# A change to a kernel

A Trainium2 kernel in raw Bass. Each change is traced through the code before it is run; then its result is given, and at the end why.

## The inputs

From the reference program:

~~~python
D_MODEL = 1024
BATCH = 1
SEQ = 256
DEPTH = 1
DEC_BATCH = 8
DEC_SEQ = 1
PAST_LEN = 2048
PAGE_SIZE = 128
SSD_HEADS = 16
SSD_HEADDIM = 64
SSD_D = SSD_HEADS * SSD_HEADDIM
SSD_GROUPS = 2
D_STATE = 128
CONV_W = 4
CONV_DIM = SSD_D + 2 * SSD_GROUPS * D_STATE
SSD_CHUNK = 64
HG_HEADS = 8
HG_DK = 128
HG_DV = 128
HG_D = HG_HEADS * HG_DV
HG_CHUNK = 32
D_MIX = SSD_D + HG_D
IN_SPLITS = (SSD_D, CONV_DIM, SSD_HEADS, HG_HEADS * HG_DK, HG_HEADS * HG_DK, HG_D, HG_D)
IN_COLS = sum(IN_SPLITS)
N_EGROUPS = 4
EXPERTS_PER_GROUP = 4
N_EXPERTS = N_EGROUPS * EXPERTS_PER_GROUP
EXPERT_FF = 512
TOP_K = 2
PLE_DIM = 256
EPS = 1e-6
kernel_name = 'hybrid_ssd_hgrn2_hmoe_decode_step'
~~~

The reference program's inputs, by name, type and shape:

~~~text
x_prompt: float32 [1, 256, 1024]
x_sample: float32 [8, 1, 1024]
state_ssm: float32 [1, 8, 16, 64, 128]
state_conv: float32 [1, 8, 3, 1536]
state_hgrn: float32 [1, 8, 8, 128, 128]
p_prompt: float32 [1, 1, 256, 256]
p_sample: float32 [1, 8, 1, 256]
norm_mix_w: float32 [1, 1024]
w_in: float32 [1, 1024, 6672]
conv_w: float32 [1, 4, 1536]
conv_b: float32 [1, 1536]
dt_bias: float32 [1, 16]
a_log: float32 [1, 16]
d_skip: float32 [1, 16]
ssd_norm_w: float32 [1, 1024]
lb_logits: float32 [2, 1024]
hg_norm_w: float32 [1, 1024]
w_out: float32 [1, 2048, 1024]
norm_ffn_w: float32 [1, 1024]
w_router_group: float32 [1, 1024, 4]
b_router_group: float32 [1, 4]
w_router_expert: float32 [1, 1024, 16]
b_router_expert: float32 [1, 4, 4]
w_exp_gate: float32 [1, 16, 1024, 512]
w_exp_up: float32 [1, 16, 1024, 512]
w_exp_down: float32 [1, 16, 512, 1024]
norm_ple_w: float32 [1, 1024]
w_ple_gate: float32 [1, 1024, 1024]
w_ple_proj: float32 [1, 256, 1024]
final_norm_w: float32 [1024]
~~~

## The kernel

This version passes the check below. Parts that the changes do not touch are left out, as marked.

~~~python
from contextlib import ExitStack
import concourse.bass as bass
import numpy as np
from concourse import mybir
ALU = mybir.AluOpType
ACT = mybir.ActivationFunctionType
AX = mybir.AxisListType
F32 = mybir.dt.float32
BF16 = mybir.dt.bfloat16
P = 128
D = 1024
NP_, NS = 256, 8
T = NP_ + NS
KT = D // P
# ... lines 15 to 26 left out
TOK = [(0, 128), (128, 128), (256, 8)]
# ... lines 28 to 41 left out
R_CW, R_CB, R_SN, R_HN, R_MIX, R_FFN, R_PLE, R_FIN, R_LB = 0, 48, 60, 68, 76, 84, 92, 100, 108
R_N = 124
def constants():
    i = np.arange(P)
    row, col = i[:, None], i[None, :]
# ... lines 47 to 64 left out
    def add(self, *name):
        self.at[name] = len(self.at)
# ... lines 67 to 79 left out
def make_jobs():
    a, v = JobList(), JobList()
    for ft in range(KT):
# ... lines 83 to 98 left out
    for tt in range(2):
        for half in range(2):
# ... lines 101 to 109 left out
    for tt in range(2):
        for half in range(2):
            a.add("vtok", tt, half)
    for half in range(2):
        a.add("vs", half)
    for h in range(HH):
        for tt in range(2):
# ... lines 117 to 131 left out
    v.add("os", HH - 1)
    for h in range(HH):
        a.add("on", h)
# ... lines 135 to 140 stand in the diff
            a.add("ht", tt, half)
    v.add("cnt")
    for i in range(2):
# ... lines 144 to 146 left out
    for c in range(KT):
        a.add("pp", c)
    for ft in range(KT):
# ... lines 150 to 160 stand in the diff
    ds = bass.ds
    def dram(name, shape):
        return nc.dram_tensor(name, shape, F32, kind="Internal").ap()
    bc_rows = dram("bc_rows", (NS, 2 * G * N))
    v_rows = dram("v_rows", (NS, HH * DV))
# ... lines 166 to 172 left out
    with ctx:
        def sb(name, shape):
            return ctx.enter_context(nc.sbuf_tensor(name, shape, F32))
        def sem(name):
            return ctx.enter_context(nc.semaphore(name))
        K = sb("K", [P, K_N])
        ident = K[:, K_ID:K_ID + P]
        ones = K[:, K_ONES:K_ONES + P]
        eps = K[:, K_EPS:K_EPS + 1]
        xT = sb("xT", [P, KT, T])
        hT = sb("hT", [P, KT, T])
        sq = sb("sq", [P, KT, T])
        prm = sb("prm", [P, R_N + 8])
        rstd = sb("rstd", [P, 2, T])
        arena = sb("arena", [P, ARENA])
        used = [0]
        def carve(*shape, at=None):
            if at is not None:
                used[0] = at
            n = int(np.prod(shape))
            v = arena[:, used[0]:used[0] + n]
            used[0] += n
            assert used[0] <= ARENA, used[0]
            if len(shape) == 1:
                return v
            names = "abcd"[:len(shape)]
            return v.rearrange(f"p ({' '.join(names)}) -> p {' '.join(names)}",
                               **{c: s for c, s in zip(names, shape)})
# ... lines 201 to 235 left out
        QK.append(carve(2, 8, NP_, at=temp))
# ... lines 237 to 268 left out
        wpp = carve(2, D)
        ptok = carve(3, PLE)
        assert used[0] <= slot0 + 12288
        pT = carve(2, T, at=12288)
        gs = carve(2, T)
        ostage = carve(3, D)
        sm = [0]
        def small(*shape):
            n = int(np.prod(shape))
            v = smalls[:, sm[0]:sm[0] + n]
            sm[0] += n
            assert sm[0] <= 900
# ... lines 281 to 298 left out
        DX = small(NS, KT)
        EX = small(NS, KT)
        xds = small(NS, KT)
        yss = small(NS, KT)
# ... lines 303 to 307 left out
        wr = sb("wr", [P, KT, 20])
        rb = sb("rb", [P, 20])
        rt = sb("rt", [P, 3, 20])
        rs = sb("rs", [P, 18, 3, 4])
# ... lines 312 to 317 stand in the diff
        eax = sq[0:NS, 4:8, :].rearrange("p a b -> p (a b)")[:, 0:D]
        bank = [ctx.enter_context(nc.psum_tensor(f"bank{i}", [P, 512], F32)) for i in range(8)]
        a_full, a_took = sem("a_full"), sem("a_took")
        v_full, v_took = sem("v_full"), sem("v_took")
# ... lines 322 to 326 left out
        ld_r = sem("ld_r")
        w_slot = [sem("w_slot0"), sem("w_slot1")]
        sq_done, norm_done = sem("sq_done"), sem("norm_done")
# ... lines 330 to 360 left out
        xg_clear = sem("xg_clear")
        pair_in, acc_ready = sem("pair_in"), sem("acc_ready")
        main, over = ExpertSems(sem, "m"), ExpertSems(sem, "o")
# ... lines 364 to 369 stand in the diff
        def _(eng):
            eng.dma_start(K[:, :], consts).then_inc(ld_k, 16)
            for i, (t0, n) in enumerate(TOK):
                src = ins["x_prompt"][0, t0:t0 + n] if i < 2 else ins["x_sample"][:, 0]
# ... lines 374 to 377 left out
            for g, c in enumerate(starts):
                if g >= 2:
                    eng.wait_ge(a_full, ja["proj", 4 * g - 5] + 1)
                eng.dma_start(W[:, g % 2].rearrange("p (k c) -> p k c", k=KT), w_in[:, :, c:c + 512]
                              ).then_inc(w_slot[g % 2], 16)
            def w_out_group(g):
                if g < 2:
                    eng.wait_ge(a_full, ja["proj", 4 * (11 + g) + 3] + 1)
                else:
                    eng.wait_ge(v_full, jv["mix", 2 * (g - 2) + 1] + 1)
# ... lines 388 to 391 left out
            def weights(m, t, ex, h, p, first):
                for k, (name, slot, full, used_by) in enumerate((
# ... lines 394 to 404 left out
            def ple_weights(done):
                eng.dma_start(ptok[:, 0:2], ins["p_prompt"][0, 0].rearrange("(t p) c -> p t c", p=P)).then_inc(done, 16)
                eng.dma_start(ptok[0:NS, 2], ins["p_sample"][0, :, 0]).then_inc(done, 16)
                eng.dma_start(wpp[:, :], w_pp).then_inc(done, 16)
            eng.wait_ge(v_full, jv["os", HH - 1] + 1)
            eng.wait_ge(a_took, ja["sth", HH - 1] + 1)
# ... lines 411 to 414 left out
            eng.wait_ge(v_full, jv["mix", KT - 1] + 1)
# ... lines 416 to 445 left out
                eng.wait_ge(main.sent[p], 16 * (E // 2))
            for k in range(TOP_K):
                r = pair_rows[k * T:(k + 1) * T]
# ... lines 449 to 455 stand in the diff
        @block.gpsimd
        def _(eng):
            eng.dma_start(dpair[0:KT], ins["d_skip"][0].rearrange("(f h) -> f h", h=2)).then_inc(ld_p, 16)
# ... lines 459 to 462 left out
            eng.dma_start(wr[:, :, 0:4], ins["w_router_group"][0].rearrange("(k p) c -> p k c", p=P)).then_inc(ld_r, 16)
            eng.dma_start(wr[:, :, 4:20], ins["w_router_expert"][0].rearrange("(k p) c -> p k c", p=P)).then_inc(ld_r, 16)
            eng.dma_start(rb[:, 0:4], ins["b_router_group"][0:1].to_broadcast([P, 4])).then_inc(ld_r, 16)
            eng.dma_start(rb[:, 4:20], ins["b_router_expert"][0:1].rearrange("o g e -> o (g e)").to_broadcast([P, E])
                          ).then_inc(ld_r, 16)
# ... lines 468 to 480 left out
            eng.wait_ge(v_took, jv["bcs"] + 1)
# ... lines 482 to 485 left out
            eng.wait_ge(a_took, ja["tail", 2] + 1)
# ... lines 487 to 507 left out
            eng.wait_ge(a_took, ja["st", 1] + 1)
            eng.dma_start(outs[2][0, 0].rearrange("h p n -> (h p) n").rearrange("(f q) n -> q f n", q=P),
                          stage).then_inc(st_out, 16)
            eng.wait_ge(a_took, ja["vs", 1] + 1)
# ... lines 512 to 515 left out
            for b in range(NS):
                s2_store(b)
                if b + 2 < NS:
                    vb_load(b + 2)
                    eng.wait_ge(v_full, jv["os", b] + 1)
                    eng.wait_ge(s2_out[b % 2], 16 * (b // 2 + 1))
                    s2_load(b + 2)
            eng.wait_ge(a_took, ja["sth", HH - 1] + 1)
# ... lines 524 to 531 left out
            eng.wait_ge(v_full, jv["mix", KT - 1] + 1)
# ... lines 533 to 572 left out
        def _(eng):
            mm = nc.tensor.matmul
# ... lines 575 to 577 left out
            def open_a(*name):
                n = ja[name]
                bank_a(n)
                return bank[n % 4]
            def open_v(*name):
                n = jv[name]
                if n >= 4:
                    eng.wait_ge(v_took, n - 3)
                return bank[4 + n % 4]
            def norm_part(k, c):
                ps = open_a("norm", k) if c == 0 else bank[ja["norm", k] % 4]
                eng.wait_ge(sq_done, k * KT + c + 1)
                last = mm(ps[:, 0:T], ones, sq[:, c], start=(c == 0), stop=(c == KT - 1))
                if c == KT - 1:
                    last.then_inc(a_full, 1)
# ... lines 593 to 683 left out
            def diff(h):
# ... lines 685 to 690 left out
                mm(ps[:, NP_:384], AM[:, 1, h], causal, start=True, stop=True, skip_group_check=True).then_inc(a_full, 1)
            def y_head(h):
# ... lines 693 to 699 left out
                if h % 2:
                    last.then_inc(v_full, 1)
# ... lines 702 to 707 left out
            for i in range(2):
# ... lines 709 to 714 left out
                last.then_inc(a_full, 1)
            for tt in range(2):
                for half in range(2):
# ... lines 718 to 721 left out
                    last.then_inc(a_full, 1)
            for half in range(2):
# ... lines 724 to 726 left out
                last.then_inc(a_full, 1)
            def levels(h):
                qk, hl = QK[h // 2 % 2], h % 2
                eng.wait_ge(qk_ready, 16 * (h // 2 + 1))
                for tt in range(2):
                    tk = slice(tt * P, (tt + 1) * P)
                    for b in range(2):
# ... lines 734 to 741 left out
                        last.then_inc(v_full, 1)
                ps = open_v("off", h)
                mm(ps[:, 0:P], qk[:, hl, 7, 0:P], qk[:, hl, 7, P:NP_], start=True, stop=True).then_inc(v_full, 1)
            def decode_out(b):
# ... lines 746 to 749 left out
                last.then_inc(v_full, 1)
            def head_out(h):
# ... lines 752 to 757 left out
                last.then_inc(a_full, 1)
                ps = open_a("o", h)
                eng.wait_ge(at_ready, 2 * (h + 1))
                eng.wait_ge(v_took, jv["off", h] + 1)
                mm(ps[:, 0:NP_], vtok[:, 0, hc], AT[:, hl, 0:NP_], start=True, stop=False, skip_group_check=True)
                mm(ps[:, P:NP_], vtok[:, 1, hc], AT[:, hl, NP_:384], start=False, stop=True, skip_group_check=True
                   ).then_inc(a_full, 1)
                ps = open_a("sth", h)
                eng.wait_ge(a_took, ja["klt", h] + 1)
                for tt in range(2):
                    last = mm(ps[:, 0:DV], klt[:, hl, tt], vtok[:, tt, hc], start=(tt == 0), stop=(tt == 1))
                last.then_inc(a_full, 1)
            for h in range(HH):
# ... lines 771 to 773 left out
                if h == Y_NORM_AT:
                    for g in range(G):
# ... lines 776 to 779 left out
                        last.then_inc(a_full, 1)
# ... lines 781 to 791 left out
            def mix(c, ks):
                g = c // 2
                s = (13 + g) % 2
                if 0 in ks:
# ... lines 796 to 798 left out
                    ps = open_v("mix", c)
                ps = bank[4 + jv["mix", c] % 4]
                w = W[:, s].rearrange("p (k c) -> p k c", k=16)
                for k in ks:
# ... lines 803 to 805 left out
                    last = mm(ps[:, 0:T], w[:, k, (c % 2) * P:(c % 2) * P + P], x, start=(k == 0), stop=(k == 15))
                if 15 in ks:
                    last.then_inc(v_full, 1)
            for c in range(4):
                mix(c, range(KT))
            for h in range(HH):
                ps = open_a("on", h)
                eng.wait_ge(sq_m, 2 + h // 4)
# ... lines 814 to 838 stand in the diff
                c = slice(E * i, E * i + E)
                for k in range(min(i + 1, 3)):
                    last = mm(ps[:, c], ones if k < i else K[:, K_CAUSAL:K_CAUSAL + P], Mt[:, k],
                              start=(k == 0), stop=(k == min(i, 2)))
            last.then_inc(v_full, 1)
            def table(ps, first, turns, ready, used_, done):
                for t in range(first, turns):
                    eng.wait_ge(ready, t + 1)
                    for i in range(3):
                        last = mm(ps[:, RV * (t - first):RV * (t - first + 1)], OH[:, t % OH_SLOTS, i], rv[:, i, t % E], start=(i == 0), stop=(i == 2))
                    last.then_inc(used_ if t < turns - 1 else done, 1)
            table(open_v("tab", 0), 0, TAB0, oh_ready, oh_used, v_full)
            table(open_v("tab", 1), TAB0, E, oh_ready, oh_used, v_full)
            def gate(m, t, h, p, wait=True):
# ... lines 853 to 857 left out
                for k in range(KT):
                    last = mm(bank[p][:, :], xgT[:, p, k], wg[:, k], start=(k == 0), stop=(k == KT - 1))
# ... lines 860 to 927 left out
            eng.wait_ge(a_took, ja["ht", 2, 1] + 1)
            eng.wait_ge(v_took, jv["tab", 1] + 1)
# ... lines 930 to 932 left out
            with eng.If(crowded > P):
                table(bank[4], 0, 2 * E, o_oh_ready, o_oh_used, o_tab)
# ... lines 935 to 938 left out
            for c in range(2):
                ps = open_a("pT", c)
                for i, (t0, n) in enumerate(TOK):
                    last = nc.tensor.transpose(ps[:, t0:t0 + n], ptok[0:n, i, c * P:(c + 1) * P], ident[0:n, 0:n])
                last.then_inc(a_full, 1)
            eng.wait_ge(a_took, ja["pT", 1] + 1)
            for c in range(KT):
                ps = open_a("pp", c)
                for k in range(2):
                    last = mm(ps[:, 0:T], wpp[:, k, c * P:(c + 1) * P], pT[:, k], start=(k == 0), stop=(k == 1))
                last.then_inc(a_full, 1)
            for ft in range(KT):
                ps = open_v("yt", ft)
                eng.wait_ge(acc_ready, 3)
# ... lines 953 to 981 stand in the diff
            def full(*name):
                n = ja[name]
                eng.wait_ge(a_full, n + 1)
                return bank[n % 4]
            for r, name, rows in ((R_CW, "conv_w", 48), (R_CB, "conv_b", 12), (R_SN, "ssd_norm_w", 8),
                                  (R_HN, "hg_norm_w", 8), (R_MIX, "norm_mix_w", 8), (R_FFN, "norm_ffn_w", 8),
                                  (R_PLE, "norm_ple_w", 8)):
# ... lines 989 to 992 left out
            eng.dma_start(prow[R_FIN:R_FIN + 8], ins["final_norm_w"].rearrange("(c p) -> c p", p=P)).then_inc(ld_prm, 16)
            eng.dma_start(prow[R_LB:R_LB + 16], ins["lb_logits"].rearrange("r (c p) -> (r c) p", p=P)).then_inc(ld_prm, 16)
            def root(k):
                activation(rstd[:, 1], full("norm", k)[:, 0:T], ACT.Sqrt, scale=1.0 / D, bias=eps).then_inc(a_took, 1)
            def square(c, sem_, count):
                eng.wait_ge(sem_, count)
                activation(sq[:, c], xT[:, c], ACT.Square).then_inc(sq_done, 1)
            eng.wait_ge(ld_k, 16)
            for ft in range(KT):
                ps = full("xT", ft)[:, 0:T]
                activation(sq[:, ft], ps, ACT.Square).then_inc(sq_done, 1)
                activation(xT[:, ft], ps, ACT.Copy).then_inc(a_took, 1)
# ... lines 1005 to 1021 left out
            activation(dt2, dt1, ACT.Exp, scale=-1.0).then_inc(sp, 1)
# ... lines 1023 to 1025 left out
            activation(ea[0:NS], av[0:NS, 2], ACT.Exp).then_inc(ea_ready, 1)
            for n in range(P_Q, P_Q + 4):
                proj(n)
            activation(btok[:, :, :].rearrange("p a b -> p (a b)"), full("btok")[:, :], ACT.Copy).then_inc(a_took, 1)
            activation(wdec[:, :, :].rearrange("p a b -> p (a b)"), full("w")[:, 0:2 * H], ACT.Exp).then_inc(a_took, 1)
            for i in range(3):
                activation(tail[0:11, i * 512:(i + 1) * 512], full("tail", i)[0:11, :], ACT.Copy).then_inc(a_took, 1)
            def f_gates(h):
                ps = full("proj", P_F + h)[:, 0:T]
                activation(KK[:, h], ps, ACT.Sigmoid, scale=-1.0).then_inc(hg_sig, 1)
                activation(PR[:, P_F + h], ps, ACT.Sigmoid).then_inc(a_took, 1)
            eng.wait_ge(v_full, jv["dts"] + 1)
            for n in range(P_Q + 4, P_V + 4):
# ... lines 1039 to 1050 left out
                for f in range(KT):
                    activation(U1[:, b % 2, f], BCb[b % 4][:, (f // 4) * N:(f // 4 + 1) * N], ACT.Copy,
                               scale=xds[:, b, f:f + 1]).then_inc(u1_ready, 1)
            eng.wait_ge(s1_new, NS * KT)
            for n in range(P_V + 4, P_V + 8):
                proj(n)
            for h in range(H):
                if h >= 4:
                    eng.wait_ge(v_full, jv["y", (h - 4) // 2] + 1)
                activation(EM[:, h % 4], full("diff", h)[:, 0:384], ACT.Exp).then_inc(a_took, 1)
            for i in range(2):
                activation(stage[:, 4 * i:4 * i + 4].rearrange("p a b -> p (a b)"), full("st", i)[:, :],
                           ACT.Copy).then_inc(a_took, 1)
            eng.wait_ge(tail_out, 32)
            eng.wait_ge(bcs_out, 16)
            for tt in range(2):
                for half in range(2):
                    activation(vtok[:, tt, 512 * half:512 * half + 512], full("vtok", tt, half)[:, :],
                               ACT.Copy).then_inc(a_took, 1)
            eng.wait_ge(v_took, jv["y", KT - 1] + 1)
            for half in range(2):
                activation(vss[:, 512 * half:512 * half + 512], full("vs", half)[0:NS, :], ACT.Copy).then_inc(a_took, 1)
            def decode_kv(b):
                eng.wait_ge(vb_in[b % 2], 16 * (b // 2 + 1))
                for h in range(HH):
                    x = vb[:, b % 2, h * DV:(h + 1) * DV]
                    activation(x, x, ACT.Copy, scale=KK[:, h, NP_ + b:NP_ + b + 1]).then_inc(u2_ready, 1)
            def head_take(h):
# ... lines 1079 to 1081 left out
                activation(klt[:, hl].rearrange("p a b -> p (a b)"), full("klt", h)[:, 0:NP_], ACT.Copy).then_inc(a_took, 1)
                activation(PR[:, P_F + h, 0:NP_], full("o", h)[:, 0:NP_], ACT.Copy).then_inc(a_took, 1)
                if h == 0:
                    eng.wait_ge(vs_out, 16)
                activation(stage_h[:, h], full("sth", h)[:, 0:DV], ACT.Copy).then_inc(a_took, 1)
            eng.wait_ge(hg_fk, 2 * HH)
            decode_kv(0)
            for h in range(HH):
                if h == Y_NORM_AT:
# ... lines 1091 to 1095 left out
                    eng.wait_ge(a_took, ja["yn", 1] + 1)
                    activation(rstd[:, :, :], rstd[:, :, :], ACT.Exp, scale=-0.5).then_inc(sd_m, 1)
# ... lines 1098 to 1104 left out
            eng.wait_ge(v_took, jv["os", HH - 1] + 1)
            eng.wait_ge(a_took, ja["sth", HH - 1] + 1)
            for i in range(2):
                activation(osq[:, 4 * i:4 * i + 4], PR[:, P_F + 4 * i:P_F + 4 * i + 4], ACT.Square).then_inc(sq_m, 1)
            for h in range(HH):
                activation(ms[:, h], full("on", h)[:, 0:T], ACT.Ln, scale=1.0 / DV, bias=eps).then_inc(a_took, 1)
            eng.wait_ge(a_took, ja["on", HH - 1] + 1)
            for i in range(2):
                activation(ms[:, 4 * i:4 * i + 4], ms[:, 4 * i:4 * i + 4], ACT.Exp, scale=-0.5).then_inc(sd_m, 1)
# ... lines 1114 to 1116 left out
            def turned_rows(m, t, p):
                for half in range(2):
                    eng.wait_ge(m.x_full, t * 2 + (half + 1))
                    activation(xgT[:, p, 4 * half:4 * half + 4].rearrange("p k c -> p (k c)"), bank[2 + half][:, :],
                               ACT.Copy).then_inc(m.x_took, 1)
            def silu(m, t, p, wait=True):
# ... lines 1123 to 1125 left out
                activation(sil[:, p], bank[p][:, :], ACT.Silu).then_inc(m.g_took, 1)
            def turned_act(m, t, p):
                eng.wait_ge(m.t_full, t + 1)
                activation(actT[:, p].rearrange("p k c -> p (k c)"), bank[p][:, :], ACT.Copy).then_inc(m.t_took, 1)
# ... lines 1130 to 1145 left out
                turned_act(m, n - 1, 1)
            eng.wait_ge(r_in, 1)
            activation(rs[:, 1], rs[:, 0], ACT.Exp).then_inc(r_exp, 1)
            for i, (t0, n) in enumerate(TOK):
# ... lines 1150 to 1158 stand in the diff
            eng.wait_ge(tab_ready, 1)
            crowded = eng.value_load(most[0:1, 0:1], min_val=0, max_val=T)
            with eng.If(crowded > P):
                experts(over, 2 * E)
            for c in range(2):
                activation(pT[:, c], full("pT", c)[:, 0:T], ACT.Copy).then_inc(a_took, 1)
            for c in range(KT):
                activation(ple_in[:, c], full("pp", c)[:, 0:T], ACT.Copy).then_inc(a_took, 1)
            eng.wait_ge(hrow_out, 48)
            for c in range(KT):
# ... lines 1169 to 1184 stand in the diff
            def link(ins_, chain=dve):
                own[chain] += 1
                ins_.then_inc(chain, 1)
                eng.wait_ge(chain, own[chain])
            def full(*name):
                n = jv[name]
                eng.wait_ge(v_full, n + 1)
                return bank[4 + n % 4]
            def took(*name):
                eng.wait_ge(v_took, jv[name] + 1)
            def tt(out, a, b, op=ALU.mult):
                return nc.vector.tensor_tensor(out, a, b, op)
            def ts(out, a, s1, op0, s2=None, op1=None):
                if op1 is None:
                    return nc.vector.tensor_scalar(out, a, s1, None, op0)
                return nc.vector.tensor_scalar(out, a, s1, s2, op0, op1)
            def stt(out, a, s, b, op0, op1):
                return nc.vector.scalar_tensor_tensor(out, a, s, b, op0, op1)
            def col(r):
                return prm[:, r:r + 1]
# ... lines 1205 to 1210 stand in the diff
                for ft in range(KT):
                    stt(hT[:, ft], xT[:, ft], col(row + ft), rstd[:, 0], ALU.mult, ALU.mult).then_inc(norm_done, 1)
            nc.vector.tensor_copy(prm[:, 0:R_N], full("prm")[:, 0:R_N]).then_inc(v_took, 1)
            took("prm")
            norm(0, R_MIX)
            eng.wait_ge(ld_p, 32)
            nc.vector.tensor_copy(drow[0:KT].rearrange("f (h p) -> f h p", h=2), spread(dpair[0:KT], HD)
# ... lines 1218 to 1222 left out
            nc.vector.tensor_copy(prm[:, R_N:R_N + KT], full("prmD")[:, 0:KT]).then_inc(v_took, 1)
            nc.vector.tensor_copy(convu.rearrange("p c b k -> p (c b k)"), full("cst")[:, 0:288]).then_inc(v_took, 1)
            took("cst")
            eng.wait_ge(lb_exp, 2)
            link(tt(lbe[:, 1], lbt[:, 0], lbt[:, 1], ALU.add))
            link(nc.vector.reciprocal(lbe[:, 2], lbe[:, 1]))
            tt(lb, lbt[:, 0], lbe[:, 2])
            link(tt(oml, lbt[:, 1], lbe[:, 2]))
            for c in range(CT):
                eng.wait_ge(a_took, ja["proj", c] + 1)
# ... lines 1233 to 1246 left out
            tt(dtr[0:NS, 2], ps[0:NS, 2 * H:3 * H], dtb[0:NS], ALU.add).then_inc(v_took, 1)
# ... lines 1248 to 1251 left out
            ts(dt3, dt2, 1.0, ALU.add).then_inc(sp, 1)
# ... lines 1253 to 1261 left out
            stt(av, dtv, -1.0, aneg.rearrange("p (o h) -> p o h", o=1).to_broadcast([P, 3, H]),
                ALU.mult, ALU.mult).then_inc(dt_ready, 1)
            eng.wait_ge(dt_ready, 1)
            nc.vector.tensor_copy(dtx.rearrange("p (h q) -> p h q", q=HD), spread(dtv[0:NS, 2], HD)).then_inc(dtx_ready, 1)
            eng.wait_ge(ea_ready, 1)
            nc.vector.tensor_copy(eax.rearrange("p (h q) -> p h q", q=HD), spread(ea[0:NS], HD)).then_inc(dtx_ready, 1)
            after = K[:, K_AFTER:K_AFTER + P].rearrange("p (o s) -> p o s", o=1).to_broadcast([P, H, P])
            nc.vector.tensor_copy(bcs, full("bcs")[0:NS, :]).then_inc(v_took, 1)
            for g in range(G):
                tt(CBm[:, g], full("cb", g)[:, 0:384], K[:, K_CAUSAL:K_CAUSAL + 384]).then_inc(v_took, 1)
            ps = full("dts")
            link(nc.vector.tensor_copy(DX, ps[:, 0:64].rearrange("p (f b) -> p b f", f=KT)))
            nc.vector.tensor_copy(EX, ps[:, 64:128].rearrange("p (f b) -> p b f", f=KT)).then_inc(v_took, 1)
            took("dts")
            tt(xds, CV[:, 0:KT, NP_:T].rearrange("p f b -> p b f"), DX).then_inc(xds_ready, 1)
            for i in range(2):
                for half in range(2):
                    tt(xdt[:, i, 512 * half:512 * half + 512].rearrange("p (h q) -> p h q", q=HD),
                       full("xs", i, half)[:, :].rearrange("p (h q) -> p h q", q=HD),
                       spread(dtv[:, i, 8 * half:8 * half + 8], HD)).then_inc(v_took, 1)
            for i in range(2):
                tt(AM[:, i], after, spread(av[:, i], P)).then_inc(am_ready, 1)
            took("xs", 1, 1)
            eng.wait_ge(a_took, ja["w"] + 1)
            for i in range(2):
                tt(xw[:, i].rearrange("p (h q) -> p h q", q=HD), xdt[:, i].rearrange("p (h q) -> p h q", q=HD),
                   spread(wdec[:, i], HD)).then_inc(xw_ready, 1)
            for b in range(NS):
# ... lines 1290 to 1292 left out
                for f in range(KT):
                    eng.wait_ge(u1_ready, b * KT + f + 1)
                    st = S1[:, b % 4, f]
                    stt(st, st, EX[:, b, f:f + 1], U1[:, s, f], ALU.mult, ALU.add).then_inc(u1_used, 1)
                for f in range(KT):
                    eng.wait_ge(u1_used, b * KT + f + 1)
                    nc.vector.tensor_tensor_reduce(
                        U1[:, s, f], S1[:, b % 4, f], BCb[b % 4][:, (G + f // 4) * N:(G + f // 4 + 1) * N], 1.0, 0.0,
                        ALU.mult, ALU.add, yss[:, b, f:f + 1]).then_inc(s1_new, 1)
            eng.wait_ge(s1_new, NS * KT)
            link(tt(DX, CV[:, 0:KT, NP_:T].rearrange("p f b -> p b f"),
                    prm[:, R_N:R_N + KT].rearrange("p (o f) -> p o f", o=1).to_broadcast([P, NS, KT])))
            eng.wait_ge(a_took, ja["tail", 2] + 1)
            link(tt(PR[:, 0:KT, NP_:T].rearrange("p f b -> p b f"), yss, DX, ALU.add))
            def forget(h):
                eng.wait_ge(hg_sig, h + 1)
                eng.wait_ge(a_took, ja["proj", P_F + h] + 1)
                if h:
                    eng.wait_ge(hg_fk, 2 * h)
                ts(KK[:, h], KK[:, h], oml[:, h:h + 1], ALU.mult).then_inc(hg_fk, 1)
                ts(PR[:, P_F + h], PR[:, P_F + h], oml[:, h:h + 1], ALU.mult, lb[:, h:h + 1], ALU.add).then_inc(hg_fk, 1)
# ... lines 1314 to 1318 left out
            def tree(pair, first=0, stop=8):
# ... lines 1320 to 1324 left out
                if pair >= 2 and first == 0:
                    eng.wait_ge(v_full, jv["off", 2 * pair - 3] + 1)
# ... lines 1327 to 1346 left out
                if stop == 8:
                    if pair >= 2:
                        eng.wait_ge(a_full, ja["klt", 2 * pair - 3] + 1)
# ... lines 1350 to 1358 left out
            def y_take(f):
                stt(PR[:, f, 0:NP_], CV[:, f, 0:NP_], col(R_N + f), full("y", f)[:, 0:NP_], ALU.mult, ALU.add
                    ).then_inc(v_took, 1)
            for h in range(H):
                eng.wait_ge(a_took, ja["diff", h] + 1)
# ... lines 1364 to 1367 left out
            eng.wait_ge(a_full, ja["st", 1] + 1)
            eng.wait_ge(st_out, 16)
            eng.wait_ge(hg_fk, 2 * HH)
            def mask(h, i, b):
# ... lines 1372 to 1374 left out
                tt(LVt[:, i, 4 * b:4 * b + 4].rearrange("p a b -> p (a b)"), full("lv", h, i, b)[:, :],
                   K[:, K_LM + 512 * b:K_LM + 512 * b + 512]).then_inc(v_took, 1)
# ... lines 1377 to 1382 left out
            for h in range(HH):
# ... lines 1384 to 1386 left out
                if h >= 2:
                    eng.wait_ge(a_full, ja["o", h - 2] + 1)
                level_sum(h, 0)
                mask(h, 1, 1)
                nc.vector.tensor_copy(AT[:, h % 2, P:2 * P], full("off", h)[:, 0:P]).then_inc(v_took, 1)
                level_sum(h, 1)
                if h:
                    nc.vector.tensor_copy(o[:, :, NP_ + h - 1], full("os", h - 1)[:, 0:HH]).then_inc(v_took, 1)
                eng.wait_ge(s2_in[h % 2], 16 * (h // 2 + 1))
                for k in range(HH):
                    eng.wait_ge(u2_ready, h * HH + k + 1)
                    st = S2[:, h % 2, k]
                    stt(st, st, PR[:, P_F + k, NP_ + h:NP_ + h + 1], vb[:, h % 2, k * DV:(k + 1) * DV],
                        ALU.mult, ALU.add).then_inc(s2_new, 1)
                if h < HH - 2:
                    tree(h // 2 + 1, 4 * (h % 2), 4 * (h % 2) + 4)
                if h == Y_NORM_AT - 2:
                    eng.wait_ge(a_took, ja["proj", P_Z + KT - 1] + 1)
                    tt(y, y, PR[:, P_Z:P_Z + KT]).then_inc(y_raw, 1)
                if h == HH - 1:
                    eng.wait_ge(sd_m, 1)
                    eng.wait_ge(y_raw, 1)
                    for f in range(KT):
                        stt(y[:, f], y[:, f], col(R_SN + f), rstd[:, f // 4], ALU.mult, ALU.mult).then_inc(mixed, 1)
            nc.vector.tensor_copy(o[:, :, T - 1], full("os", HH - 1)[:, 0:HH]).then_inc(v_took, 1)
            for h in range(HH):
                if h % 4 == 0:
                    eng.wait_ge(sq_m, 2 + h // 4)
                    eng.wait_ge(a_took, ja["proj", P_G + KT - 1] + 1)
                last = stt(o[:, h], o[:, h], col(R_HN + h), PR[:, P_G + h], ALU.mult, ALU.mult)
            link(last)
            for h in range(HH):
                if h % 4 == 0:
                    eng.wait_ge(sd_m, 2 + h // 4)
# ... lines 1421 to 1427 stand in the diff
                link(nc.vector.tensor_reduce(out, x, AX.X, op))
            def first_max(out, x, tmp, m):
                red(m, x, ALU.max)
# ... lines 1431 to 1433 left out
                link(tt(out, tmp, bc(m), ALU.is_equal))
            w4 = K[:, K_W4:K_W4 + 4].rearrange("p (o e) -> p o e", o=1).to_broadcast([P, 3, 4])
            link(nc.vector.memset(rt[:, :, :], 0.0))
# ... lines 1437 to 1445 stand in the diff
            tt(rs[:, 0], lg, bc(r1[:, 0]), ALU.subtract).then_inc(r_in, 1)
            link(tt(rs[:, 3], lg, rb[:, 0:4].rearrange("p (o e) -> p o e", o=1).to_broadcast([P, 3, 4]), ALU.add))
            ohg = rs[:, 5]
# ... lines 1449 to 1451 left out
            link(nc.vector.reciprocal(r1[:, 2], r1[:, 1]))
# ... lines 1453 to 1457 left out
            link(tt(g4, rt[:, :, 4:20].rearrange("p t (g e) -> p t g e", g=EG), ohb))
# ... lines 1459 to 1465 left out
            link(stt(rs[:, 13], rs[:, 12], -BIG, rs[:, 11], ALU.mult, ALU.add))
# ... lines 1467 to 1496 left out
            nc.vector.tensor_reduce(most[:, :], ps[:, 3 * E:4 * E], AX.X, ALU.max).then_inc(v_took, 1)
# ... lines 1498 to 1520 left out
            tables(full("tab", 0), TAB0, 0).then_inc(v_took, 1)
# ... lines 1522 to 1524 left out
            tables(full("tab", 1), E - TAB0, TAB0).then_inc(v_took, 1)
# ... lines 1526 to 1533 left out
            def result(m, t, h, p, wait=True):
                for half in range(2):
# ... lines 1536 to 1538 left out
                    nc.vector.tensor_copy(ys[:, p, 512 * half:512 * half + 512], bank[6 + half][:, :]).then_inc(m.d_took, 1)
# ... lines 1540 to 1556 left out
            with eng.If(crowded > P):
                one_hots(0, 2 * E, E, o_oh_ready, o_oh_used)
                eng.wait_ge(o_tab, 1)
                link(tables(bank[4], 2 * E, E), o_dve)
# ... lines 1561 to 1563 left out
                    eng.wait_ge(main.sent[p], 16 * (E // 2))
                experts(over, 2 * E, E)
            eng.wait_ge(pair_in, 64)
            for i, (t0, n) in enumerate(TOK):
# ... lines 1568 to 1579 stand in the diff
        "w_exp_gate", "w_exp_up", "w_exp_down", "norm_ple_w", "w_ple_gate", "w_ple_proj", "final_norm_w"]
_OUTS = [(1, NP_, D), (NS, 1, D), (1, 1, H, HD, N), (1, 1, 3, CONV), (1, 1, HH, DK, DV),
         (1, NS, H, HD, N), (1, NS, 3, CONV), (1, NS, HH, DK, DV)]
def kernel(**inputs):
# ... lines 1584 to 1593 left out
    outs = [nc.dram_tensor(f"out_{i}", shape, F32, kind="ExternalOutput").ap() for i, shape in enumerate(_OUTS)]
# ... lines 1595 to 1597 left out
~~~

## The check

Each version is built for the chip and then run in the instruction-level simulator with its race detector on. The run must end, and the outputs must be finite and agree with the reference within bounds. A version can fail by a data race, a semaphore race, a deadlock, NaN or inf, wrong values, a read of memory that it has not written, or a refusal by the build. The simulator fills memory that was never written with NaN and refuses most reads of bytes that still belong to an earlier tile. The race detector takes semaphore waits and drains, with what follows from them, as order. Queue order serves between TensorE's matmuls and transposes, except in the row-tile case below; on another engine it does not order a compute instruction's write after an earlier compute instruction's read, whatever the distance. It also counts as data races, when nothing orders them, two engines on one PSUM bank and 32-partition quadrant, reads included; two matmuls from different row tiles of one tiling mode into one bank and quadrant; and two Pool instructions in which different Q7 cores both read or both write the same 16 partitions, the cores being counted from each operand's start partition. A wait on an engine's compute instruction covers its earlier compute instructions. Most reads of SBUF or PSUM bytes last written under another tensor's name are refused, padding included.

## Change 1, to the kernel above

~~~diff
--- before.py
+++ after.py
@@ -135,6 +135,7 @@
     for c in range(KT):
         v.add("mix", c)
     a.add("norm", 1)
+    v.add("rlog")
     v.add("rt")
     for tt in range(3):
         for half in range(2):
@@ -150,11 +151,12 @@
         v.add("yt", ft)
     a.add("norm", 2)
     for c in range(KT):
-        a.add("pg", c)
+        v.add("pg", c)
     a.add("norm", 3)
+    v.add("sd")
     for tt in range(3):
         for half in range(2):
-            a.add("out", tt, half)
+            (v if tt == 1 else a).add("out", tt, half)
     return a, v
 def build(nc, ins, outs, consts):
     ja, jv = make_jobs()
@@ -312,6 +314,7 @@
         gates = sb("gates", [P, 3, E])
         r1 = sb("r1", [P, 8, 3])
         chips = sb("chips", [P, 2])
+        rtok = sb("rtok", [P, 2, 3])
         row_of = ctx.enter_context(nc.sbuf_tensor("rows", [P, 2, 3 * E], mybir.dt.uint32))
         most = ctx.enter_context(nc.sbuf_tensor("most", [P, 1], mybir.dt.int32))
         dtx = sq[0:NS, 0:4, :].rearrange("p a b -> p (a b)")[:, 0:D]
@@ -364,6 +367,7 @@
         o_tab, o_tab_took, o_oh_ready, o_oh_used = sem("o_tab"), sem("o_tab_took"), sem("o_oh_ready"), sem("o_oh_used")
         wp_again = sem("wp_again")
         ld_pg, ld_pp, x_new = sem("ld_pg"), sem("ld_pp"), sem("x_new")
+        rtok_ready, gs_out = sem("rtok_ready"), sem("gs_out")
         o_store = sem("o_store")
         block = ctx.enter_context(nc.Block())
         @block.sync
@@ -449,7 +453,10 @@
                 eng.dma_start(pairs[:, 0:2, k], r[0:NP_].rearrange("(t p) d -> p t d", p=P)).then_inc(pair_in, 16)
                 eng.dma_start(pairs[0:NS, 2, k], r[NP_:T]).then_inc(pair_in, 16)
             for tt, (t0, n) in enumerate(TOK):
-                eng.wait_ge(a_took, ja["out", tt, 1] + 1)
+                if tt == 1:
+                    eng.wait_ge(v_took, jv["out", tt, 1] + 1)
+                else:
+                    eng.wait_ge(a_took, ja["out", tt, 1] + 1)
                 dst = outs[0][0, t0:t0 + n] if tt < 2 else outs[1][:, 0]
                 eng.dma_start(dst, ostage[0:n, tt]).then_inc(o_store, 16)
             eng.wait_ge(o_store, 48)
@@ -814,25 +821,44 @@
                 mm(ps[:, 0:T], ones, osq[:, h], start=True, stop=True).then_inc(a_full, 1)
             for c in range(4):
                 mix(c, range(KT, 16))
+            def router_part(k):
+                ps = open_v("rlog") if k == 0 else bank[4 + jv["rlog"] % 4]
+                eng.wait_ge(norm_done, KT + k + 1)
+                last = mm(ps[0:20, 0:T], wr[:, k], hT[:, k], start=(k == 0), stop=(k == KT - 1))
+                if k == KT - 1:
+                    last.then_inc(v_full, 1)
+            def turn_factors(ps, col):
+                for i, (t0, n) in enumerate(TOK):
+                    last = nc.tensor.transpose(ps[0:n, col + i:col + i + 1], rstd[0:1, 1, t0:t0 + n], ident[0:1, 0:1])
+                return last
+            eng.wait_ge(ld_r, 64)
             for c in range(4, KT):
                 mix(c, range(16))
                 norm_part(1, c - 4)
+                if c >= 6:
+                    for k in ((0, 1, 2, 3) if c == 6 else (4, 5)):
+                        router_part(k)
             for c in range(4, KT):
+                if c >= 6:
+                    router_part(c)
                 norm_part(1, c)
-            eng.wait_ge(ld_r, 64)
+            def h_row(i, half):
+                t0, n = TOK[i]
+                ps = open_a("ht", i, half)
+                for j in range(4):
+                    last = nc.tensor.transpose(ps[0:n, j * P:(j + 1) * P], hT[:, 4 * half + j, t0:t0 + n], ident)
+                last.then_inc(a_full, 1)
+            for half in range(2):
+                h_row(0, half)
             ps = open_v("rt")
+            eng.wait_ge(v_took, jv["rlog"] + 1)
             for i, (t0, n) in enumerate(TOK):
-                for k in range(KT):
-                    if i == 0:
-                        eng.wait_ge(norm_done, KT + k + 1)
-                    last = mm(ps[0:n, 20 * i:20 * i + 20], hT[:, k, t0:t0 + n], wr[:, k], start=(k == 0), stop=(k == KT - 1))
-            last.then_inc(v_full, 1)
-            for i, (t0, n) in enumerate(TOK):
+                nc.tensor.transpose(ps[0:n, 20 * i:20 * i + 20], rstd[0:20, 0, t0:t0 + n], ident[0:20, 0:20])
+            eng.wait_ge(a_took, ja["norm", 1] + 1)
+            turn_factors(ps, 60).then_inc(v_full, 1)
+            for i in range(1, 3):
                 for half in range(2):
-                    ps = open_a("ht", i, half)
-                    for j in range(4):
-                        last = nc.tensor.transpose(ps[0:n, j * P:(j + 1) * P], hT[:, 4 * half + j, t0:t0 + n], ident)
-                    last.then_inc(a_full, 1)
+                    h_row(i, half)
             eng.wait_ge(mt_ready, 3)
             ps = open_v("cnt")
             for i in range(4):
@@ -953,29 +979,37 @@
                 for i, (t0, n) in enumerate(TOK):
                     last = nc.tensor.transpose(ps[:, t0:t0 + n], acc[0:n, i, ft * P:(ft + 1) * P], ident[0:n, 0:n])
                 last.then_inc(v_full, 1)
-            for c in range(KT):
-                norm_part(2, c)
             eng.wait_ge(ld_pg, 32)
             for c in range(KT):
                 w = WP[:, c // 4].rearrange("p (k c) -> p k c", k=KT)
-                ps = open_a("pg", c)
+                ps = open_v("pg", c)
                 for k in range(KT):
                     if c == 0:
                         eng.wait_ge(norm_done, 2 * KT + k + 1)
                     last = mm(ps[:, 0:T], w[:, k, (c % 4) * P:(c % 4 + 1) * P], hT[:, k], start=(k == 0), stop=(k == KT - 1))
-                last.then_inc(a_full, 1)
-                if c > 4:
-                    norm_part(3, c - 5)
-            for c in range(3, KT):
+                last.then_inc(v_full, 1)
+                if c == 0:
+                    for k in range(KT):
+                        norm_part(2, k)
+                if c >= 4:
+                    norm_part(3, c - 4)
+            for c in range(4, KT):
                 norm_part(3, c)
-            for i, (t0, n) in enumerate(TOK):
-                for half in range(2):
-                    ps = open_a("out", i, half)
-                    if i == 0:
-                        eng.wait_ge(norm_done, 3 * KT + 4 * half + 4)
-                    for j in range(4):
-                        last = nc.tensor.transpose(ps[0:n, j * P:(j + 1) * P], hT[:, 4 * half + j, t0:t0 + n], ident)
-                    last.then_inc(a_full, 1)
+            def out_row(ps, i, half):
+                t0, n = TOK[i]
+                eng.wait_ge(norm_done, 3 * KT + 4 * half + 4)
+                for j in range(4):
+                    last = nc.tensor.transpose(ps[0:n, j * P:(j + 1) * P], hT[:, 4 * half + j, t0:t0 + n], ident)
+                return last
+            for half in range(2):
+                out_row(open_a("out", 0, half), 0, half).then_inc(a_full, 1)
+            ps = open_v("sd")
+            eng.wait_ge(a_took, ja["norm", 3] + 1)
+            turn_factors(ps, 0).then_inc(v_full, 1)
+            for half in range(2):
+                out_row(open_v("out", 1, half), 1, half).then_inc(v_full, 1)
+            for half in range(2):
+                out_row(open_a("out", 2, half), 2, half).then_inc(a_full, 1)
         @block.scalar
         def _(eng):
             activation = nc.scalar.activation
@@ -1150,9 +1184,11 @@
                 if i == 1:
                     eng.wait_ge(r_in, 2)
                     activation(rs[:, 9], rs[:, 8], ACT.Exp).then_inc(r_exp, 1)
+                if i == 0:
+                    eng.wait_ge(rtok_ready, 1)
                 for half in range(2):
                     activation(htok[0:n, i, 512 * half:512 * half + 512], full("ht", i, half)[0:n, :],
-                               ACT.Copy).then_inc(a_took, 1)
+                               ACT.Copy, scale=rtok[0:n, 0, i:i + 1]).then_inc(a_took, 1)
                 eng.wait_ge(a_took, ja["ht", i, 1] + 1)
                 eng.dma_start(h_rows[t0:t0 + n], htok[0:n, i]).then_inc(hrow_out, 16)
             experts(main, E)
@@ -1169,16 +1205,19 @@
                 square(c, v_took, jv["yt", c] + 1)
             root(2)
             for c in range(KT):
+                eng.wait_ge(v_took, jv["pg", c] + 1)
+                activation(gs[:, c % 2], gs[:, c % 2], ACT.Sigmoid).then_inc(gs_out, 1)
                 if c >= 2:
                     square(c - 2, x_new, c - 1)
-                activation(gs[:, c % 2], full("pg", c)[:, 0:T], ACT.Sigmoid).then_inc(a_took, 1)
             for c in (KT - 2, KT - 1):
                 square(c, x_new, c + 1)
             root(3)
-            for i, (t0, n) in enumerate(TOK):
+            eng.wait_ge(rtok_ready, 2)
+            for i in (0, 2):
+                t0, n = TOK[i]
                 for half in range(2):
                     activation(ostage[0:n, i, 512 * half:512 * half + 512], full("out", i, half)[0:n, :],
-                               ACT.Copy).then_inc(a_took, 1)
+                               ACT.Copy, scale=rtok[0:n, 1, i:i + 1]).then_inc(a_took, 1)
         @block.vector
         def _(eng):
             own = {dve: 0, o_dve: 0}
@@ -1205,6 +1244,13 @@
             def spread(x, n):
                 rows = x.shape[0]
                 return x.rearrange("p (h o) -> p h o", o=1).to_broadcast([rows, x.shape[1], n])
+            def weighted(c, job, row):
+                took(job, c)
+                ts(hT[:, c], xT[:, c], col(row + c), ALU.mult).then_inc(norm_done, 1)
+            def token_factors(k, ps):
+                nc.vector.reciprocal(rtok[:, k, 0:2], ps[:, 0:2])
+                nc.vector.reciprocal(rtok[0:NS, k, 2:3], ps[0:NS, 2:3]).then_inc(rtok_ready, 1)
+                eng.wait_ge(rtok_ready, k + 1)
             def norm(k, row):
                 eng.wait_ge(a_took, ja["norm", k] + 1)
                 link(nc.vector.reciprocal(rstd[:, 0], rstd[:, 1]))
@@ -1421,7 +1467,9 @@
                 tt(o[:, h], o[:, h], ms[:, h]).then_inc(mixed, 1)
             for c in range(KT):
                 tt(xT[:, c], xT[:, c], full("mix", c)[:, 0:T], ALU.add).then_inc(v_took, 1)
-            norm(1, R_FFN)
+                if c:
+                    weighted(c - 1, "mix", R_FFN)
+            weighted(KT - 1, "mix", R_FFN)
             def bc(x, n=4):
                 return x.rearrange("p (t o) -> p t o", o=1).to_broadcast([P, 3, n])
             def red(out, x, op):
@@ -1437,9 +1485,11 @@
             eng.wait_ge(mixers_done, 1)
             for i in range(3):
                 link(nc.vector.memset(Mt[:, i], 0.0))
+            nc.vector.tensor_copy(rstd[0:20, 0], full("rlog")[0:20, 0:T]).then_inc(v_took, 1)
             ps = full("rt")
-            link(nc.vector.tensor_copy(rt[:, 0:2], ps[:, 0:40].rearrange("p (t c) -> p t c", c=20)))
-            nc.vector.tensor_copy(rt[0:NS, 2], ps[0:NS, 40:60]).then_inc(v_took, 1)
+            token_factors(0, ps[:, 60:63])
+            tt(rt[:, 0:2], ps[:, 0:40].rearrange("p (t c) -> p t c", c=20), spread(rtok[:, 0, 0:2], 20))
+            ts(rt[0:NS, 2], ps[0:NS, 40:60], rtok[0:NS, 0, 2:3], ALU.mult).then_inc(v_took, 1)
             took("rt")
             lg = rt[:, :, 0:4]
             red(r1[:, 0], lg, ALU.max)
@@ -1568,12 +1618,28 @@
                 tt(acc[0:n, i], pairs[0:n, i, 0], pairs[0:n, i, 1], ALU.add).then_inc(acc_ready, 1)
             for ft in range(KT):
                 tt(xT[:, ft], xT[:, ft], full("yt", ft)[:, 0:T], ALU.add).then_inc(v_took, 1)
-            norm(2, R_PLE)
-            for c in range(KT):
-                eng.wait_ge(a_took, ja["pg", c] + 1)
+                if ft:
+                    weighted(ft - 1, "yt", R_PLE)
+            weighted(KT - 1, "yt", R_PLE)
+            eng.wait_ge(a_took, ja["norm", 2] + 1)
+            link(nc.vector.reciprocal(rstd[:, 0], rstd[:, 1]))
+            def gate_in(c):
+                tt(gs[:, c % 2], full("pg", c)[:, 0:T], rstd[:, 0]).then_inc(v_took, 1)
+            def add_ple(c):
+                eng.wait_ge(gs_out, c + 1)
                 link(tt(gs[:, c % 2], gs[:, c % 2], ple_in[:, c]))
                 tt(xT[:, c], xT[:, c], gs[:, c % 2], ALU.add).then_inc(x_new, 1)
-            norm(3, R_FIN)
+                eng.wait_ge(x_new, c + 1)
+                ts(hT[:, c], xT[:, c], col(R_FIN + c), ALU.mult).then_inc(norm_done, 1)
+            for c in range(KT + 1):
+                if c < KT:
+                    gate_in(c)
+                if c:
+                    add_ple(c - 1)
+            token_factors(1, full("sd"))
+            for half in range(2):
+                ts(ostage[:, 1, 512 * half:512 * half + 512], full("out", 1, half)[:, :], rtok[:, 1, 1:2], ALU.mult
+                   ).then_inc(v_took, 1)
 _INS = ["x_prompt", "x_sample", "state_ssm", "state_conv", "state_hgrn", "p_prompt", "p_sample", "norm_mix_w",
         "w_in", "conv_w", "conv_b", "dt_bias", "a_log", "d_skip", "ssd_norm_w", "lb_logits", "hg_norm_w",
         "w_out", "norm_ffn_w", "w_router_group", "b_router_group", "w_router_expert", "b_router_expert",
~~~

### Trace

1. The diff, in order.
 - Jobs: `rlog` is added on the v list before `rt`. The `pg` jobs move from a (banks 0-3) to v (banks 4-7). `sd` is new on v, and the `out` jobs of tt 1 move to v.
 - New SBUF `rtok` [P,2,3] (24 bytes per partition) and new semaphores `rtok_ready`, `gs_out`.
 - Sync: the output store for tt 1 waits on `v_took`.
 - PE, router: logits are formed as [20,T] in `rlog`, then turned back through `rstd[0:20, 0]`. Norm factors are turned from `rstd[0:1, 1]`. The `ht` transposes are regrouped.
 - PE, tail: `pg 0` comes before `norm 2`, `norm 3` parts run inside the `pg` loop, and `out` is split over both bank sets.
 - ACT: `htok` and `ostage` copies take a per-row scale, and the sigmoid runs in place in `gs`.
 - Vector: `weighted` writes `hT` without the norm factor. `token_factors`, `gate_in` and `add_ple` are new, and `norm(1..3)` is gone.

2. Job order for `rlog`. PE opens `rlog` after `mix(6)` but before `mix(7)`, although the list puts it after `mix 7`. Does the count on `v_full` go wrong? Increments fire only at the last matmul. `mix 7` increments at k=15, and `router_part(7)` increments later, so the order is mix 7, rlog. Opening `rlog` at job n waits for `v_took` n-3, that is mix 4 taken. `mix 7` waits for mix 3. The two use neighbouring banks, so open groups do not share a bank. Closed.

3. Router waits. `router_part(k)` needs `norm_done` KT+k+1. `weighted(k)` runs after the take of mix k+1. Parts 0-3 need mix 4 taken, and parts 4 and 5 after `mix(7)` need mix 6 taken; both were filled by then. Part 6 needs mix 7, already filled. No cycle appears. `eng.wait_ge(ld_r, 64)` stands ahead of the first part, and gpsimd issues those loads early.

4. First `weighted` writes of `hT`. The former readers are the projections. Vector has waited on `full("mix", c)`, and PE issued the projections earlier, so that wait covers them. `took(job, c)` covers the `xT` write being read. Closed.

5. The turn-back. Vector copies `rlog` to `rstd[0:20, 0]` and increments `v_took`. PE waits `eng.wait_ge(v_took, jv["rlog"] + 1)` before transposing. For `rstd[0:1, 1]` it waits on `a_took` for `norm 1`. Old readers of both planes, the `y` products, raised `mixed`, which lies behind the mix jobs. Output rows are [n,20] at columns 0-59 and [n,1] at columns 60-62, all in one bank, with no accumulation. Closed as far as the printed lines go.

6. Scaling. `token_factors` takes reciprocals of the square roots for tiles 0 and 1 on 128 rows, then tile 2 on 8 rows. Its own `rtok_ready` wait follows. The `rt` products have one PSUM input and one SBUF input, which the PSUM page of the Trainium skill allows on VectorE. ACT reads `rtok[0:n, 0, i:i+1]` with n=8 for tile 2, so the unwritten rows are not read.

7. Could ACT and PE lock up around `ht`? PE issues ht(0,0) and ht(0,1), then `rt`, and only then ht(1,*). The latter need banks freed by the last `on` job and `norm 1`; ht(2,0) needs ht(0,0) taken. ACT takes ht(0,0) after `rtok_ready` 1, which vector gives after `rt` is full. Nothing loops among these lines. The increment of `mixers_done`, which vector awaits ahead of `rlog`, is in left-out lines.

8. Tail, `gs` slots. `gate_in(c)` writes `gs[:, c % 2]`. Iteration c runs `gate_in(c)` and then `add_ple(c-1)`. Slot reuse at c=2 follows `add_ple(0)`, which waited for `x_new` 1, so the earlier read is finished. ACT waits for `v_took` of pg c, and vector waits for `gs_out` c+1. Closed.

9. Tail, progress. `pg 0` runs on PE, then `norm 2` completes and ACT takes the root. Vector makes `rstd[:, 0]` and runs `gate_in(0)`. At c=4 PE runs `norm_part(3, 0)`, needing ACT's `square(0, x_new, 1)`. That follows sigmoid 2, and pg 2 is already issued. At c=7 part 3 needs sigmoid 5, also issued. No deadlock.

10. Tail, `hT`. What does each `pg` read? The loop is `for k in range(KT): ... mm(ps[:, 0:T], w[:, k, ...], hT[:, k], ...)`. So all eight jobs read all eight slices, `hT[:, 0]` included, and those slices must hold the R_PLE weighting throughout. Now `add_ple(c)` ends with `ts(hT[:, c], xT[:, c], col(R_FIN + c), ALU.mult).then_inc(norm_done, 1)`. The removed `norm(3, R_FIN)` made this write only after `a_took` of `norm 3`, whose last parts PE issued after every `pg`. Does anything replace that order?

11. First trips by hand. Vector at c=0: `gate_in(0)`, after pg 0 is full. At c=1: `gate_in(1)`, after pg 1 is full; then `add_ple(0)` waits for `gs_out` 1, updates `xT[:, 0]`, waits for `x_new` 1 and writes `hT[:, 0]`. The furthest PE job awaited is pg 1. PE meanwhile goes to pg 2, whose k=0 matmul reads `hT[:, 0]`. Its open waits only for yt 6 to be taken. The `norm_done` wait is under `if c == 0`, and `norm_part(3, ...)` does not start until after pg 4. Vector does not wait for pg 2 before this write, since `gate_in(2)` comes later. PE does not wait for the write before pg 2's read. The read of `hT[:, 0]` in pg 2 and the write are unordered in both directions.

12. Middle and last trips. pg 3 is equally unordered against the write of `hT[:, 0]`. pg 6 opens after `v_took` of pg 2, that is after `gate_in(2)`, which vector issues after `add_ple(0)`. It therefore reads the overwritten slice 0 by order. pg 7 opens after `gate_in(3)`, behind `add_ple(1)`, and reads slices 0 and 1 overwritten. Those sums lack the PLE weights and use the updated residual, so the gates would also be wrong in value.

13. Can `ready` counts mask this? At c=4 PE waits for `sq_done` of `square(0)`, triggered by `x_new` 1, which is raised before the `hT` write. That gives pg 5 no order after it either. The hazard stands.

14. Remaining end. `sd` waits for `a_took` of `norm 3`, the `out` transposes wait for `norm_done` 3*KT+4*half+4, and tt 1 is stored after `v_took` of `out 1 1`. ACT's copies wait for `rtok_ready` 2. Nothing further is found.

15. Weighing. The early write of `hT` by `add_ple` against the `pg` reads is certain on every schedule, because no wait joins them from pg 2 onward. The wrong gates of pg 6 and pg 7 come from the same cause but show only when outputs are compared. The detector should report an SBUF data race on `hT` between VectorE and TensorE first.

Verdict before the run: it fails with a data race (chance of passing: 3 in 100).

### Result

The version failed with a data race.

~~~text
RaceCondition: Single-core race (core 0)
WRITE(hT) without proper synchronization with prior op READ(hT) which is PE instruction #1815, but this WRITE is only synchronized with PE instructions through #1806.
Prior Instruction I-3289 :  PE Matmult wait:S[v_took]>=89 out=[dt.float32@bank4_set:[[512, 128], [1, 264]]] in=[dt.float32@hT_set:[[2112, 128], [1, 264]], dt.float32@arena_set+27428:[[43400, 128], [1, 128]]] start_tensor_calc=True stop_tensor_calc=False tile_size=(128, 128) tile_position=(0, 0) 
Current Instruction I-5832 : DVE TensorScalarPtr wait:S[x_new]>=1 out=[dt.float32@hT_set:[[2112, 128], [1, 264]]] in=[dt.float32@xT_set:[[2112, 128], [1, 264]], dt.float32@prm_set+100:[[132, 128], [1, 1]]] op0=AluOpType.mult reverse0=False op1=AluOpType.bypass reverse1=False apply_transpose=False is_tensor_scalar_addr=False is_scalar_tensor_tensor=False is_tensor_tensor_scan=False negate_second_output=False  update:S[norm_done]++1
~~~

## Trying a fix

Steps 10 to 12 found it: DVE I-5832 is `add_ple(0)`'s `hT[:, 0]` write, after its `x_new` 1 wait; PE I-3289 (#1815) is `pg` 2's read, beyond #1806. Separately, `sd` never raises `v_took`, leaving the `out 1 1` wait one short; both are mended.

~~~diff
--- before.py
+++ after.py
@@ -1249,5 +1249,7 @@
                 ts(hT[:, c], xT[:, c], col(row + c), ALU.mult).then_inc(norm_done, 1)
             def token_factors(k, ps):
-                nc.vector.reciprocal(rtok[:, k, 0:2], ps[:, 0:2])
+                first = nc.vector.reciprocal(rtok[:, k, 0:2], ps[:, 0:2])
+                if k:
+                    first.then_inc(v_took, 1)
                 nc.vector.reciprocal(rtok[0:NS, k, 2:3], ps[0:NS, 2:3]).then_inc(rtok_ready, 1)
                 eng.wait_ge(rtok_ready, k + 1)
@@ -1631,5 +1633,4 @@
                 tt(xT[:, c], xT[:, c], gs[:, c % 2], ALU.add).then_inc(x_new, 1)
                 eng.wait_ge(x_new, c + 1)
-                ts(hT[:, c], xT[:, c], col(R_FIN + c), ALU.mult).then_inc(norm_done, 1)
             for c in range(KT + 1):
                 if c < KT:
@@ -1637,4 +1638,6 @@
                 if c:
                     add_ple(c - 1)
+            for c in range(KT):
+                ts(hT[:, c], xT[:, c], col(R_FIN + c), ALU.mult).then_inc(norm_done, 1)
             token_factors(1, full("sd"))
             for half in range(2):
~~~

The moved writes follow `full("pg", 7)`, which covers every `pg` read, and `x_new` 8. That wait stays in `add_ple`, where it also protects `gs`. `norm_part(3, ...)` needs only `sq`, so no cycle arises. The take for `sd` makes three increments through `out 1 1`; it precedes the second read of that bank, but no later v job reopens it. The left-out `mixers_done` lines and numerical bounds remain the chief risk. Chance of passing: 86 in 100.

The patched version passed the check.

The run confirms that the patched version passes in the simulator; it was not run on a chip. The `sd` hunk was not tested alone, so its hang is not proven. "`pg` 2's read" is likely false: pg 2's eight matmuls fill #1807 to #1814, so #1815 is likely pg 3's first. The `hT` move cures the race. It gives up weighting each slice for R_FIN inside the loop; `norm_part(3, ...)` stays there.

## Why change 1 failed

The deciding rule comes from the message: a write needs synchronization after a prior read. VectorE had awaited only pg 0 and pg 1 when `add_ple(0)` wrote slice 0. In the kernel before the change, `norm(3, R_FIN)` protected the buffer.

The second rule: each v job owes one `v_took` increment, since waits use its place in the list.

A chip would be harmed: pg 6 opens after `gate_in(2)`, issued behind the slice 0 overwrite, so its sums use wrong values (not run).

The trace in hindsight. The verdict before the run was right, by the real cause. Steps 10 and 11 decided it.

Step 14 is false: "tt 1 is stored after `v_took` of `out 1 1`" and "Nothing further is found". `sd` is a v job, but `token_factors(1, full("sd"))` increments only `rtok_ready`. By the printed lines `v_took` therefore stops at `jv["out", 1, 1]`, one short of the sync wait for `jv["out", tt, 1] + 1`: a hang (not run alone, the race came first). The patched version raises `v_took` at the first reciprocal when `k` is 1.

Step 13 is false as well. ACT issues `square(0, x_new, 1)` after its wait for `v_took` of pg 2, which is `gate_in(2)`, and VectorE issues that behind the slice 0 write. `norm_part(3, 0)` waits for that square, so pg 5 is ordered after the write and reads the overwritten slice too. Only pg 2 to pg 4 are unordered against the slice 0 write, so "no wait joins them from pg 2 onward" in step 15 is too wide. Step 12 is short for the same reason: through `norm_part(3, 1)` and `norm_part(3, 2)`, pg 6 also reads slice 1 overwritten and pg 7 also reads slice 2.

The wrong gates of step 12 also disappear in the patched version, since the R_FIN writes follow `gate_in(7)`. Step 5 and the `mixers_done` remark in step 7 rested on left-out lines.

To carry over. When a late normalisation is split per slice and moved into a loop, check that each slice written back is no longer read by later jobs of that loop; and when a job is added to a list that numbers a semaphore, find the increment that consumes it.
